# A change to a kernel

A Trainium2 kernel in raw Bass. Each change is traced through the code before it is run; then its result is given, and at the end why.

## The inputs

From the reference program:

~~~python
D_MODEL = 1024
BATCH = 1
SEQ = 256
DEPTH = 1
D_MIX = D_MODEL
HEAD_DIM = 64
SB_HEADS = 8
SB_WIDTH = SB_HEADS * HEAD_DIM
SG_HEADS = 8
SG_WIDTH = SG_HEADS * HEAD_DIM
D_IN = 3 * SB_WIDTH + 2 * SG_WIDTH
CHUNK = 128
Q_BLOCK = 128
N_GROUPS = 4
EXPERTS_PER_GROUP = 8
TOP_K = 2
D_EXPERT = 512
EPS = 1e-6
DA_HEADS = 4
DA_DIM = 64
NSA_HEADS = 8
NSA_GROUPS = 2
NSA_DIM = 64
NSA_CMP_BLOCK = 32
NSA_SEL_BLOCK = 64
NSA_TOPN = 16
NSA_WINDOW = 512
NSA_CMP_HIDDEN = 256
MEM_LEN = 256
CA_HEADS = 4
CA_DIM = 128
PEER_HEADS = 8
PEER_NKEYS = 128
PEER_EXPERTS = PEER_NKEYS * PEER_NKEYS
PEER_DKEY = 256
PEER_TOPK = 16
PEER_CHUNK = 128
DA_QK = DA_HEADS * 2 * DA_DIM
DA_V = DA_HEADS * 2 * DA_DIM
NSA_Q = NSA_HEADS * NSA_DIM
NSA_KV = 6 * NSA_GROUPS * NSA_DIM
NSA_G = NSA_HEADS * 3
IN_SIZES = (DA_QK, DA_QK, DA_V, NSA_Q, NSA_KV, NSA_G, D_MODEL, D_MODEL)
IN_TOTAL = DA_QK * 2 + DA_V + NSA_Q + NSA_KV + NSA_G + 2 * D_MODEL
_drawn_inputs = setup_inputs
def setup_inputs(seed=0):
    out = dict(first_inputs(seed))
    for name, value in second_inputs(seed + 1).items():
        if name != "x":
            out[name + "_2"] = value
    return out
def setup_inputs(seed=0):
    import zlib
    import numpy as np
    out = dict(_drawn_inputs(seed))
    spreads = {}
    factors = {'sg_norm_g': 4.612,
     'b_spatial': 3.265,
     'sb_out_norm_g': 3.105,
     'sg_out_norm_g': 3.976,
     'ffn_norm_g': 2.678,
     'b_router_group': 4.22,
     'b_router_expert': 4.327,
     'norm_mix_2': 4.17,
     'diff_subln_2': 5.756,
     'nsa_cmp_pos_2': 3.514,
     'nsa_ck_w1_2': 2.689,
     'nsa_ck_w2_2': 2.679,
     'norm_cross_2': 8.0,
     'norm_mem_2': 8.0,
     'norm_ffn_2': 45.961,
     'norm_final_2': 8.027}
    for name, (base, spread) in spreads.items():
        noise = np.random.default_rng([zlib.crc32(name.encode()), seed]).standard_normal(out[name].shape)
        drawn = base * np.exp(spread * noise) if base else spread * noise
        out[name] = __import__('jax').numpy.asarray(drawn.astype(out[name].dtype))
    for name, factor in factors.items():
        out[name] = (out[name] * factor).astype(out[name].dtype)
    return out
~~~

## The kernel

This version passes the check below. Parts that the changes do not touch are left out, as marked.

~~~python
from contextlib import ExitStack
import concourse.bass as bass
from concourse import mybir
F32 = mybir.dt.float32
F32R = mybir.dt.float32r
U32 = mybir.dt.uint32
ALU = mybir.AluOpType
ACT = mybir.ActivationFunctionType
AX = mybir.AxisListType.X
EPS = 1e-6
SLOTS = 64
LOWS_BEFORE_SUB = 45
# ... lines 13 to 19 left out
class Steps:
    def __init__(self, sem, names):
        self.sem, self.names, self.count = sem, list(names), 0
        self.value = {n: i + 1 for i, n in enumerate(self.names)}
        assert len(self.value) == len(self.names)
    def up(self, name):
        assert self.names[self.count] == name, (self.names[self.count], name)
        self.count += 1
        return self.sem, 1
    def at(self, name):
        return self.sem, self.value[name]
    def end(self):
        return self.sem, len(self.names)
class Own:
    def __init__(self, sem):
        self.sem, self.count = sem, 0
    def up(self):
        self.count += 1
        return self.sem, 1
    def at(self):
        return self.sem, self.count
class Bump:
    def __init__(self, t, lo, hi):
        self.t, self.at, self.hi = t, lo, hi
# ... lines 44 to 50 left out
def program(nc, x, const, small, rows, w_in, w_sp, w_out, w_r, w_gate, w_up, w_down, mem, w_in2, ck1, ck2,
            w_a, w_b, w_out2, w_cq, w_ckv, w_co, w_pq, subk, peer_u, peer_v, fin2, out):
    with ExitStack() as ctx:
        place = {}
        def sb(name, shape, dt=F32):
            t = ctx.enter_context(nc.sbuf_tensor(name, shape, dt))
            place[name] = nc.sbuf_base - 4 * shape[1]
            return t
        def rounded(name, over, at, n):
            return nc.alloc_sbuf_tensor_at(name, [128, n], F32R, offset=place[over] + 4 * at)
        def sem(name):
            return ctx.enter_context(nc.semaphore(name))
        AR = sb("AR", [128, 8 * 4096])
        Wk = sb("Wk", [128, 9216])
        Hs = sb("Hs", [128, 2 * D])
        XSs = sb("XSs", [128, 2 * D])
        NTs = sb("NTs", [128, 8 * 256])
        CO = sb("CO", [128, sum(NC_CONST.values())])
# ... lines 69 to 74 stand in the diff
        def parts(t, widths):
            at, d = 0, {}
            for k, n in widths.items():
                d[k] = t[:, at:at + n]
                at += n
            return d
        co, sm, rw = parts(CO, NC_CONST), parts(SM, NC_SMALL), parts(RW, NC_ROWS)
        ident = co["ident"]
        H = Hs[:, :].rearrange("p (t d) -> p t d", t=2)
        XS = XSs[:, :].rearrange("p (t d) -> p t d", t=2)
        NT = NTs[:, :].rearrange("p (c t) -> p c t", c=8)
        WR = Wk[:, 8900:9188].rearrange("p (c n) -> p c n", c=8)
        HI = [rounded(f"HI{i}", "AR", (4 + i) * 4096, 4096) for i in range(2)]
        LO = [rounded(f"LO{i}", "AR", i * 4096, 4096) for i in range(4)]
        XHt, XLt = rounded("XH", "XSs", 0, 2048), rounded("XL", "NTs", 0, 2048)
        X2 = tuple(v[:, :].rearrange("p (c t) -> p c t", c=8) for v in (XHt, XLt))
        def P(b, n=1):
            return PSt[:, b * 512:(b + n) * 512]
# ... lines 93 to 99 left out
        ring = [sem(f"ring{i}") for i in range(7)]
# ... lines 101 to 120 left out
        def raw(name):
            s = loads[name][1]
            return AR[:, s * 4096:s * 4096 + 4096] if s < 6 else Wk[:, 4800:8896]
# ... lines 124 to 128 left out
            to = dst.rearrange("p (a n) -> p a n", a=src.shape[1]) if len(src.shape) == 3 else dst
            sp.dma_start(to, src).then_inc(*(arrived(name)[0], 16))
        def high_quarters(act, name, steps, quarters=range(4)):
            act.wait_ge(*arrived(name))
            w, hi = raw(name), HI[loads[name][2]][:, :]
            for k in quarters:
                cs = slice(1024 * k, 1024 * k + 1024)
                act.activation(hi[:, cs], w[:, cs], ACT.Copy).then_inc(*steps.up(f"{name}.{k}"))
        def low_quarters(eng, name, highs, steps, quarters=range(4)):
            w, hi, lo = raw(name), HI[loads[name][2]][:, :], LO[loads[name][1]][:, :]
            for k in quarters:
                cs = slice(1024 * k, 1024 * k + 1024)
                eng.wait_ge(*highs.at(f"{name}.{k}"))
# ... lines 142 to 147 stand in the diff
            mm(pe, o, lh, rh, first, False)
            mm(pe, o, lh, rl, False, False)
            return mm(pe, o, ll, rh, False, last)
        def halves_of(name):
            return (v[:, :].rearrange("p (c n) -> p c n", c=8) for v in (HI[loads[name][2]], LO[loads[name][1]]))
        def turned(pe, name, X, o, m, lows=None, xlows=None, tag=None):
            wh, wl = halves_of(name)
            ms = slice(m * 128, m * 128 + 128)
            for c in range(8):
                if lows and c % 2 == 0:
                    pe.wait_ge(*lows.at(f"{name}.{c // 2}"))
                if xlows and c % 2 == 0:
                    pe.wait_ge(*xlows.at(f"{tag}{c + 1}"))
# ... lines 161 to 194 left out
        def mean(dve, ss, width):
# ... lines 196 to 202 left out
        own, a_own = Own(sem("dve_own")), Own(sem("act_own"))
# ... lines 204 to 206 left out
        ld_x, ld_id, ld_sm, ld_co, ld_rw, ld_wr, ld_ws = (sem(f"ld_{n}") for n in ("x", "id", "sm", "co", "rw", "wr", "ws"))
        a_pe = Steps(sem("a_pe"), ["turn", *fours("q"), *fours("k"), "z0", "z1", "z2", *twos("v"), *twos("g"), *twos("u"),
                                   "sum0", "sum1", "sum2", "space", "pv", "turn2", "r00", "r01", "r10", "r11"])
        a_act = Steps(sem("a_act"), ["sq", "root", "xs0", *eights("x"), *split_steps("in0"), *split_steps("in1"), *fours("q"),
# ... lines 211 to 213 left out
        a_dve = Steps(sem("a_dve"), ["ss", "mean", "rstd", "xs1", *eights("x"), *split_steps("in0"), *split_steps("in1"),
                                     *split_steps("in2"), *split_steps("in4"), "sp0", "sp0m", "sp1", "sp2", "sp2m",
                                     *split_steps("in3"), *split_steps("out0"), "meanv", "rstdv", "vg", "min0", "min2",
                                     "mx0", "mx0u", "mx1", "mx1u", *split_steps("out1"), "meanm", "rstdm", "ms", *eights("m"),
                                     "r00", "r01", "r10", "r11"])
        a_pool = Steps(sem("a_pool"), ["ws"])
        wk = Bump(Wk, 0, 9200)
        w2 = Bump(AR, 6 * 4096, 8 * 4096)
        aq, ak = (wk(1024, "p (m t) -> p m t", m=4) for _ in range(2))
# ... lines 223 to 230 left out
        def mixers_sp(sp):
# ... lines 232 to 234 left out
            load_piece(sp, "in0")
            sp.dma_start(CO[:, 128:], const[:, 128:]).then_inc(ld_co, 16)
            sp.dma_start(RW[:, 0:1536], rows).then_inc(ld_rw, 16)
            sp.dma_start(WR, w_r.rearrange("p (c n) -> p c n", c=8)).then_inc(ld_wr, 16)
            sp.dma_start(WS, w_sp.rearrange("p (h t) -> p h t", h=8)).then_inc(ld_ws, 16)
            load_piece(sp, "in1")
            load_piece(sp, "in2")
            load_piece(sp, "in4")
            sp.wait_ge(*a_pe.at("q3"))
            load_piece(sp, "in3")
            sp.wait_ge(*a_pe.at("k3"))
            load_piece(sp, "out0")
# ... lines 247 to 256 stand in the diff
                turned(pe, "in0", X2, P(m % 2)[:, 0:256], m, *((a_dve, a_dve, "x") if m == 0 else ())).then_inc(*a_pe.up(f"q{m}"))
            for m in range(4):
                if m >= 2:
                    pe.wait_ge(*a_act.at(f"k{m - 2}"))
                turned(pe, "in1", X2, P(2 + m % 2)[:, 0:256], m, *((a_dve,) if m == 0 else ())).then_inc(*a_pe.up(f"k{m}"))
            pe.wait_ge(*a_act.at("k3"))
            for b, (kt, qt) in enumerate(blocks):
                for h in range(8):
                    r = slice(64 * (h % 2), 64 * (h % 2) + 64)
                    o = P(2 * b + h % 2)[:, (h // 2) * 128:(h // 2) * 128 + 128]
                    t = mm(pe, o, ak[r, h // 2, kt * 128:kt * 128 + 128], aq[r, h // 2, qt * 128:qt * 128 + 128], h < 2, False)
                t.then_inc(*a_pe.up(f"z{b}"))
            for name, tag, before in (("in2", "v", None), ("in4", "g", "v"), ("in3", "u", "g")):
# ... lines 270 to 281 left out
            pe.wait_ge(*a_pool.at("ws"))
            pe.wait_ge(*a_dve.at("vg"))
            pe.wait_ge(*a_act.at("u1"))
            for h in range(8):
                o = P(6 + h // 4)[:, (h % 4) * 128:(h % 4) * 128 + 128].rearrange("p (c d) -> p c d", c=2)
                t = mm(pe, o, WS[:, h, :], VG[:, :, h * 64:h * 64 + 64], True, True)
            t.then_inc(*a_pe.up("space"))
            A = T1.rearrange("p (b h t) -> p b h t", b=3, h=8)
            pe.wait_ge(*a_act.at("e2"))
            for h in range(8):
                i = h % 2 * 4 + h // 2
                cs = slice(h * 64, h * 64 + 64)
                mm(pe, P(0)[:, cs], A[:, 0, i, :], AV[:, 0, cs], True, True)
# ... lines 295 to 302 stand in the diff
                           *((a_dve, "m") if j + tt == 0 else ())).then_inc(*a_pe.up(f"r{j}{tt}"))
        def mixers_act(act):
            act.wait_ge(ld_x, 16)
            square_sum(act, H[:, 0, :], XS[:, 0, :], ST[:, 0:1]).then_inc(*a_act.up("sq"))
            act.wait_ge(*a_dve.at("mean"))
            act.activation(ST[:, 0:2], ST[:, 0:2], ACT.Sqrt).then_inc(*a_act.up("root"))
            act.wait_ge(*a_dve.at("rstd"))
            act.activation(XS[:, 0, :], H[:, 0, :], ACT.Copy, scale=ST[:, 0:1]).then_inc(*a_act.up("xs0"))
            act.wait_ge(ld_sm, 16)
            act.wait_ge(*a_pe.at("turn"))
            turn_act(act, X2, sm["g_attn"], a_act, "x")
            high_quarters(act, "in0", a_act)
            high_quarters(act, "in1", a_act)
# ... lines 316 to 358 left out
                    act.activation(l, P(2, 2), ACT.Exp).then_inc(*a_act.up("e1"))
                else:
                    act.wait_ge(*a_dve.at(f"min{b}"))
                    act.activation(l, l, ACT.Exp).then_inc(*a_act.up(f"e{b}"))
            high_quarters(act, "out1", a_act)
            for tt in range(2):
                act.wait_ge(*a_pe.at("pv"))
                square_sum(act, P(tt), SPL[:, 1024 * tt:1024 * tt + 512], ST[:, 8 + tt:9 + tt])
                act.wait_ge(*a_dve.at("mx1u"))
                t = square_sum(act, MX[:, tt, 512:1024], SPL[:, 1024 * tt + 512:1024 * tt + 1024], ST[:, 10 + tt:11 + tt])
            t.then_inc(*a_act.up("sqm"))
            act.wait_ge(*a_dve.at("meanm"))
            act.activation(ST[:, 8:12], ST[:, 8:12], ACT.Sqrt).then_inc(*a_act.up("rootm"))
            act.wait_ge(*a_pe.at("turn2"))
            turn_act(act, X2, sm["g_mix"], a_act, "m")
        def mixers_dve(dve):
            dve.wait_ge(ld_x, 16)
            square_sum_dve(dve, H[:, 1, :], XS[:, 1, :], ST[:, 1:2]).then_inc(*a_dve.up("ss"))
            dve.wait_ge(*a_act.at("sq"))
            dve.wait_ge(*a_dve.at("ss"))
            mean(dve, ST[:, 0:2], D).then_inc(*a_dve.up("mean"))
            dve.wait_ge(*a_act.at("root"))
            dve.reciprocal(ST[:, 0:2], ST[:, 0:2]).then_inc(*a_dve.up("rstd"))
            dve.wait_ge(*a_dve.at("rstd"))
            scaled(dve, XS[:, 1, :], H[:, 1, :], ST[:, 1:2]).then_inc(*a_dve.up("xs1"))
            dve.wait_ge(ld_sm, 16)
            turn_dve(dve, X2, sm["g_attn"], a_act, a_dve, "x")
            for name in ("in0", "in1", "in2", "in4"):
                low_quarters(dve, name, a_act, a_dve)
            dve.wait_ge(ld_co, 16)
            for b, (kt, qt) in enumerate(blocks):
                s = SPL[:, b * 1024:(b + 1) * 1024]
# ... lines 391 to 400 left out
            mean(dve, ST[:, 4:6], 512).then_inc(*a_dve.up("meanv"))
# ... lines 402 to 421 left out
            dve.wait_ge(*a_act.at("sqm"))
            mean(dve, ST[:, 8:12], 512).then_inc(*a_dve.up("meanm"))
            dve.wait_ge(*a_act.at("rootm"))
            dve.reciprocal(ST[:, 8:12], ST[:, 8:12]).then_inc(*a_dve.up("rstdm"))
            dve.wait_ge(*a_dve.at("rstdm"))
            for tt in range(2):
                scaled(dve, MX[:, tt, 0:512], P(tt), ST[:, 8 + tt:9 + tt])
                t = scaled(dve, MX[:, tt, 512:1024], MX[:, tt, 512:1024], ST[:, 10 + tt:11 + tt])
            t.then_inc(*a_dve.up("ms"))
            turn_dve(dve, X2, sm["g_mix"], a_act, a_dve, "m")
            for j in range(2):
                for tt in range(2):
                    h = H[:, tt, j * 512:(j + 1) * 512]
# ... lines 435 to 440 stand in the diff
        first = ["logit", "none", "group", "gmax", "gidx", "gidxf", "ghot", "gneg"]
        second = ["gone", "masked", "picked", "emax", "eidx", "eidxf", "eneg"]
        third = ["eone", "share", "hot0", "hot1", "hots", "chosen", "w0", "w1", "ws", "gates"]
        both = lambda names: [f"{n}{tt}" for n in names for tt in range(2)]
        m_pe_names = [*fours("turn"), *twos("logit"), "rank", *fours("gather0.")]
        m_act_names = ["sq", "root", "xh", *twos("gexp"), *twos("eexp")]
        m_dve_names = ["ss", "mean", "rstd", "xs", *eights("nt"), *both(first), *both(second), *both(third), "rank0", "rank1",
                       "pg0.0", "pg0.1", *eights("x0."), "rest0", "rest1", "most", "flag"]
        for ex in range(32):
            g, k4 = ex // 4, ex % 4
            m_pe_names += [f"gate{ex}", f"up{ex}", *([f"add{ex - 1}"] if ex else []), f"gsum{ex}", f"turned{ex}",
                           *([f"gather{g + 1}.{k4}"] if g < 7 else []), f"y{ex}"]
            m_act_names += [f"silu{ex}", f"hp{ex}", f"ysh{ex}"]
# ... lines 454 to 457 left out
        m_dve_names += ["r00", "r01", "r10", "r11", "ss2", "mean2", "rstd2", "normed"]
        m_pe, m_act, m_dve = Steps(sem("m_pe"), m_pe_names), Steps(sem("m_act"), m_act_names), Steps(sem("m_dve"), m_dve_names)
        m_pool = Steps(sem("m_pool"), ["xl"])
        f_pe, f_act, f_dve = sem("f_pe"), sem("f_act"), sem("f_dve")
        f_ld = [sem(f"f_ld{i}") for i in range(3)]
        wk = Bump(Wk, 0, 4800)
        w2 = Bump(AR, 6 * 4096, 8 * 4096)
        XGH = rounded("XGH", "AR", 6 * 4096 + 6144, 2048)
# ... lines 466 to 491 left out
        YL = rounded("YL", "AR", w2.at, 1024)[:, :].rearrange("p (b n) -> p b n", b=2)
        io = co["iota"]
        def experts_sp(sp):
            sp.wait_ge(*a_pe.at("r11"))
# ... lines 496 to 499 left out
                        sp.wait_ge(*m_pe.at(f"{('gate', 'up', 'y')[j % 3]}{j // 3}"))
                    load_piece(sp, name, 3)
            sp.wait_ge(*m_pe.at("y29"))
            load_piece(sp, "b0")
            sp.wait_ge(*m_pe.at("gate30"))
            load_piece(sp, "b1")
        def gather_pe(pe, g, s):
            b = g % 2
            o = P(7 if g else 4 + s).rearrange("p (c n) -> p c n", c=2)
            for k in range(2):
                for n in range(4):
                    tt = n // 2
# ... lines 512 to 517 stand in the diff
                for k in range(2):
                    for tt in range(2):
# ... lines 520 to 539 stand in the diff
                pe.wait_ge(*m_dve.at(f"ys{ex}"))
                for tt in range(2):
                    for j in range(2):
                        r = slice(64 * j, 64 * j + 64)
                        to = PT2[r, b, tt * 128:tt * 128 + 128]
                        mm(pe, P(2 * tt + j), to, YH[r, b, :], ex == 0, False)
                        t = mm(pe, P(2 * tt + j), to, YL[r, b, :], False, ex == 31)
                t.then_inc(*m_pe.up(f"add{ex}"))
            def gate_of_slots(ex):
                g, k4 = ex // 4, ex % 4
                if ex:
                    pe.wait_ge(*m_dve.at(f"hr{ex - 1}"))
                for tt in range(2):
# ... lines 553 to 598 left out
        def experts_act(act):
            act.wait_ge(*a_dve.at("r11"))
            square_sum(act, H[:, 0, :], XS[:, 0, :], ST[:, 0:1]).then_inc(*m_act.up("sq"))
            act.wait_ge(*m_dve.at("mean"))
# ... lines 603 to 687 left out
        def experts_dve(dve):
            dve.wait_ge(*a_dve.at("r11"))
# ... lines 690 to 692 left out
            mean(dve, ST[:, 0:2], D).then_inc(*m_dve.up("mean"))
# ... lines 694 to 747 left out
        rest_at = Bump(AR, 6 * 4096, 8 * 4096)
# ... lines 749 to 751 left out
        rest_places = [AR[:, 2 * 4096:3 * 4096], AR[:, 3 * 4096:4 * 4096], Wk[:, 4800:8896]]
# ... lines 753 to 765 left out
        def rest_pe(pe):
            with overflowed(pe):
                pe.wait_ge(*m_dve.at("r11"))
# ... lines 769 to 802 left out
        def rest_dve(dve):
            with overflowed(dve):
# ... lines 805 to 811 left out
                dve.wait_ge(*m_dve.at("r11"))
# ... lines 813 to 817 left out
        def first_end_act(act):
            act.wait_ge(*m_dve.at("r11"))
            square_sum(act, H[:, 0, :], XS[:, 0, :], ST[:, 0:1]).then_inc(*m_act.up("sq2"))
            act.wait_ge(*m_dve.at("mean2"))
            act.activation(ST[:, 0:2], ST[:, 0:2], ACT.Sqrt).then_inc(*m_act.up("root2"))
        def first_end_dve(dve):
            dve.wait_ge(*m_dve.at("r11"))
# ... lines 825 to 827 left out
            mean(dve, ST[:, 0:2], D).then_inc(*m_dve.up("mean2"))
# ... lines 829 to 833 left out
            t.then_inc(*m_dve.up("normed"))
# ... lines 835 to 842 left out
        b_dve_names = [*split_steps("b0"), "ss", "mean", "rstd", "xs1", *eights("x"), *split_steps("b1"), "lam0", "lam1",
# ... lines 844 to 848 left out
        for n in range(27):
# ... lines 850 to 855 left out
            if n < 24:
                b_pe_names.append(f"score{n}")
                b_dve_names += [f"dist{n}", f"mx{n}.0", f"mx{n}.1"]
                b_act_names.append(f"soft{n}")
# ... lines 860 to 882 left out
        b_dve_names += ["ssm", "meanm", *split_steps("b7"), "rstdm", "mem", *split_steps("b8"), *split_steps("b9")]
        b_dve_names += [*branch(0, ("sa", "sb", "sx")), *split_steps("kv0"), *eights("m"), *branch(1, ("sa", "sb", "sx")),
                        *split_steps("o20")]
        b_pe, b_act, b_dve = Steps(sem("b_pe"), b_pe_names), Steps(sem("b_act"), b_act_names), Steps(sem("b_dve"), b_dve_names)
        b_pool = Steps(sem("b_pool"), ["kp"])
        ld_c2 = sem("ld_c2")
        wk = Bump(Wk, 0, 9200)
        w2 = Bump(AR, 6 * 4096, 8 * 4096)
        bq, bk, qB, kV = (wk(1024, "p (m t) -> p m t", m=4) for _ in range(4))
# ... lines 892 to 918 left out
        MX2 = tuple(rounded(n, "AR", at, 2048)[:, :].rearrange("p (c t) -> p c t", c=8)
                    for n, at in (("MH", 6 * 4096), ("ML", 6 * 4096 + 2048)))
        junk = AR[:, 6 * 4096:6 * 4096 + 2048].rearrange("p (t d) -> p t d", t=2)
        ld_mem = sem("ld_mem")
        def mixers2_sp(sp):
# ... lines 924 to 926 left out
            sp.wait_ge(*m_dve.at("normed"))
            sp.dma_start(MM, mem.rearrange("(t p) d -> p t d", p=128)).then_inc(ld_mem, 16)
            for name, step in (("b4", b_pe.at("q3")), ("b5", b_pe.at("k3")),
                               ("ck0", b_pe.at("va1")), ("ck1", b_pe.at("qb3")), ("b6", b_pe.at("kv3")), ("b7", b_pe.at("vb1")),
                               ("b8", b_pe.at("cmp")), ("b9", b_pe.at("cmp")), ("wa", b_pe.at("g01")), ("wb", b_pe.at("g11")),
                               ("kv0", b_pe.at("g21")), ("o20", b_pe.at("g31"))):
                sp.wait_ge(*step)
                load_piece(sp, name)
        def score_of(n):
            if n < 8:
                return slice(64 * (n % 2), 64 * (n % 2) + 64), bq, bk, n // 2, n // 2, float(2.0 ** (-2.0 * (n // 2 + 1)))
            j, h = (n - 8) // 8, n % 8
            return slice(64 * (h // 4), 64 * (h // 4) + 64), qB, kV, h % 4, 2 + j, float(2.0 ** -(h + 1.0))
# ... lines 940 to 948 stand in the diff
                turned(pe, "b0", X2, P(m % 2)[:, 0:256], m, *((b_dve, b_dve, "x") if m == 0 else ())).then_inc(*b_pe.up(f"q{m}"))
            for m in range(4):
                if m >= 2:
                    pe.wait_ge(*b_act.at(f"k{m - 2}"))
                turned(pe, "b1", X2, P(2 + m % 2)[:, 0:256], m, *((b_dve,) if m == 0 else ())).then_inc(*b_pe.up(f"k{m}"))
            for tt in range(2):
                tokens(pe, "b2", X2, P(4 + tt), tt, *((b_dve,) if tt == 0 else ())).then_inc(*b_pe.up(f"va{tt}"))
            for name, tag, bank, before in (("b3", "qb", 0, "q"), ("b4", "kv", 2, "k")):
                for m in range(4):
                    pe.wait_ge(*b_act.at(f"{tag}{m - 2}" if m >= 2 else f"{before}{m + 2}"))
                    turned(pe, name, X2, P(bank + m % 2)[:, 0:256], m, *((b_dve,) if m == 0 else ())).then_inc(*b_pe.up(f"{tag}{m}"))
            for tt in range(2):
                tokens(pe, "b5", X2, P(6 + tt)[:, 0:280], tt, *((b_dve,) if tt == 0 else ()), ncol=280).then_inc(*b_pe.up(f"vb{tt}"))
# ... lines 962 to 1027 left out
            for n in range(27):
                if n < 24:
                    r, lq, rk, m, mk, _ = score_of(n)
# ... lines 1031 to 1083 left out
        def mixers2_act(act):
            act.wait_ge(*m_dve.at("normed"))
            act.dma_start(CK2, ck2.rearrange("p (b h n) -> p b h n", b=2, h=2)).then_inc(ld_c2, 16)
            square_sum(act, H[:, 0, :], XS[:, 0, :], ST[:, 0:1]).then_inc(*b_act.up("sq"))
            act.wait_ge(*b_dve.at("mean"))
# ... lines 1089 to 1132 left out
            for n in range(27):
                if n == 26:
                    high_quarters(act, "b6", b_act)
                if n < 24:
# ... lines 1137 to 1140 left out
                    t.then_inc(*b_act.up(f"soft{n}"))
# ... lines 1142 to 1167 left out
            for j in range(4):
# ... lines 1169 to 1172 left out
                if j == 0:
                    act.wait_ge(*b_dve.at("meanm"))
# ... lines 1175 to 1183 left out
        def mixers2_dve(dve):
            dve.wait_ge(*m_dve.at("normed"))
# ... lines 1186 to 1188 left out
            mean(dve, ST[:, 0:2], D).then_inc(*b_dve.up("mean"))
# ... lines 1190 to 1201 left out
            dve.tensor_scalar(lm[:, 4:5], lm[:, 3:4], lm[:, 2:3], -0.2, ALU.subtract, ALU.add).then_inc(*own.up())
            for name in ("b2", "b3", "b4", "b5"):
                low_quarters(dve, name, b_act, b_dve)
            dve.wait_ge(*own.at())
# ... lines 1206 to 1243 left out
            def weights(n):
                if n < 8:
                    dve.wait_ge(*b_act.at(f"soft{n + 1}"))
                    dve.reciprocal(den[:, n:n + 2, :], den[:, n:n + 2, :]).then_inc(*own.up())
                    dve.wait_ge(*own.at())
# ... lines 1249 to 1252 left out
                    t.then_inc(*own.up())
                    dve.wait_ge(*own.at())
# ... lines 1255 to 1258 left out
                else:
                    j, h = (n - 8) // 8, n % 8
                    dve.wait_ge(*b_act.at(f"soft{n}"))
                    dve.reciprocal(den[:, n, :], den[:, n, :]).then_inc(*own.up())
                    dve.wait_ge(*own.at())
# ... lines 1264 to 1269 left out
            for n in range(27):
# ... lines 1271 to 1291 left out
                elif n == 13:
                    dve.wait_ge(*b_act.at("osq1"))
                    mean(dve, ST[:, 16:24], 128).then_inc(*b_dve.up("omean"))
# ... lines 1295 to 1312 left out
            mean(dve, ST[:, 24:26], D).then_inc(*b_dve.up("meanm"))
# ... lines 1314 to 1323 left out
            def branches(tt):
                for j in range(2):
# ... lines 1326 to 1329 left out
                    dve.tensor_tensor(SGB[:, tt, cs], SGB[:, tt, cs], P(6 + j), ALU.mult).then_inc(*b_dve.up(f"sb{tt}{j}"))
                    dve.wait_ge(*b_dve.at(f"sb{tt}{j}"))
# ... lines 1332 to 1340 left out
        c_pe = Steps(sem("c_pe"), [*fours("k"), "turnx", "r00", "r01", "r10", "r11", *twos("v"), "turnz", *fours("q"), "score",
                                   *fours("turnp"), "o0", "o1", "w00", "w01", "w10", "w11"])
        c_act = Steps(sem("c_act"), [*fours("k"), *eights("x"), *split_steps("o21"), *split_steps("kv1"), "sqz", "rootz",
                                     *split_steps("cq"), *twos("v"), *eights("z"), *fours("q"), "soft", *fours("pt"),
                                     "o0", "o1", *split_steps("pq0"), *split_steps("pq1")])
        c_dve = Steps(sem("c_dve"), [*eights("x"), *split_steps("o21"), "r00", "r01", *split_steps("kv1"),
                                     "r10", "r11", "ssz", "meanz", "rstdz", "zs", *split_steps("cq"), *eights("z"),
                                     "max", "negmax", "den", "soft", *split_steps("pq0"), *split_steps("pq1"),
                                     "w00", "w01", "w10", "w11"])
        wk = Bump(Wk, 0, 9200)
        cqT, ckT = (wk(1024, "p (m t) -> p m t", m=4) for _ in range(2))
# ... lines 1352 to 1355 left out
        w2 = Bump(AR, 6 * 4096, 8 * 4096)
# ... lines 1357 to 1359 left out
        def cross_sp(sp):
            for name, step in (("o21", b_pe.at("b11")), ("kv1", b_pe.at("b11")), ("cq", c_pe.at("k3")), ("co", c_pe.at("r01")),
                               ("pq0", c_pe.at("r11")), ("pq1", c_pe.at("v1"))):
                sp.wait_ge(*step)
                load_piece(sp, name)
        def cross_pe(pe):
            for m in range(4):
                if m >= 2:
                    pe.wait_ge(*c_act.at(f"k{m - 2}"))
                turned(pe, "kv0", MX2, P(m % 2)[:, 0:256], m, *((b_dve, b_dve, "m") if m == 0 else ())).then_inc(*c_pe.up(f"k{m}"))
            pe.wait_ge(*b_dve.at("sx11"))
            pe.wait_ge(*c_act.at("k3"))
            turn_pe(pe, XS).then_inc(*c_pe.up("turnx"))
            for j, lows in ((0, b_dve), (1, c_dve)):
                for tt in range(2):
                    tokens(pe, f"o2{j}", X2, P(4 + 2 * j + tt), tt, *((lows,) if tt == 0 else ()),
                           *((c_dve, "x") if j + tt == 0 else ())).then_inc(*c_pe.up(f"r{j}{tt}"))
            for tt in range(2):
                tokens(pe, "kv1", MX2, P(tt), tt, *((c_dve,) if tt == 0 else ())).then_inc(*c_pe.up(f"v{tt}"))
            pe.wait_ge(*c_dve.at("zs"))
            pe.wait_ge(*c_act.at("v1"))
            turn_pe(pe, XS).then_inc(*c_pe.up("turnz"))
            for m in range(4):
                pe.wait_ge(*(c_act.at(f"q{m - 2}") if m >= 2 else c_dve.at("r11")))
                turned(pe, "cq", X2, P(4 + m % 2)[:, 0:256], m, *((c_dve, c_dve, "z") if m == 0 else ())).then_inc(*c_pe.up(f"q{m}"))
            pe.wait_ge(*c_act.at("q3"))
            for tt in range(2):
                for h in range(4):
# ... lines 1388 to 1393 stand in the diff
                    o = P(4 + 2 * m + pair).rearrange("p (h t) -> p h t", h=2)
                    for h in range(2):
                        for tt in range(2):
                            t = tr(pe, o[:, h, tt * 128:tt * 128 + 128], CS4[:, tt, 2 * pair + h, m * 128:m * 128 + 128])
                    t.then_inc(*c_pe.up(f"turnp{2 * m + pair}"))
            pe.wait_ge(*c_act.at("pt3"))
            for h in range(4):
                o = P(h // 2)[:, (h % 2) * 256:(h % 2) * 256 + 256]
                mm(pe, o, CV[:, 0, h * 128:h * 128 + 128], CPT[:, 0, h, :], True, False)
                t = mm(pe, o, CV[:, 1, h * 128:h * 128 + 128], CPT[:, 1, h, :], False, True)
                if h % 2:
                    t.then_inc(*c_pe.up(f"o{h // 2}"))
            pe.wait_ge(*c_act.at("o1"))
# ... lines 1407 to 1412 left out
        def cross_act(act):
            for m in range(4):
                act.wait_ge(*c_pe.at(f"k{m}"))
                act.activation(ckT[:, m, :], P(m % 2)[:, 0:256], ACT.Copy, scale=1.0).then_inc(*c_act.up(f"k{m}"))
            act.wait_ge(*c_pe.at("turnx"))
            turn_act(act, X2, None, c_act, "x")
            high_quarters(act, "o21", c_act)
            act.wait_ge(*c_pe.at("r01"))
            high_quarters(act, "kv1", c_act)
            act.wait_ge(*c_dve.at("r11"))
            square_sum(act, H[:, 0, :], XS[:, 0, :], ST[:, 0:1]).then_inc(*c_act.up("sqz"))
            act.wait_ge(*c_dve.at("meanz"))
            act.activation(ST[:, 0:2], ST[:, 0:2], ACT.Sqrt).then_inc(*c_act.up("rootz"))
            high_quarters(act, "cq", c_act)
            for tt in range(2):
                act.wait_ge(*c_pe.at(f"v{tt}"))
                act.activation(CV[:, tt, :], P(tt), ACT.Copy).then_inc(*c_act.up(f"v{tt}"))
            act.wait_ge(*c_pe.at("turnz"))
            turn_act(act, X2, sm["g_cross"], c_act, "z")
            for m in range(4):
                act.wait_ge(*c_pe.at(f"q{m}"))
                act.activation(cqT[:, m, :], P(4 + m % 2)[:, 0:256], ACT.Copy, scale=1.0).then_inc(*c_act.up(f"q{m}"))
            act.wait_ge(*c_dve.at("negmax"))
# ... lines 1436 to 1438 left out
            t.then_inc(*c_act.up("soft"))
            for m in range(2):
                for pair in range(2):
                    act.wait_ge(*c_pe.at(f"turnp{2 * m + pair}"))
                    act.activation(CPT[:, m, 2 * pair:2 * pair + 2, :], P(4 + 2 * m + pair).rearrange("p (h t) -> p h t", h=2),
                                   ACT.Copy).then_inc(*c_act.up(f"pt{2 * m + pair}"))
            for i in range(2):
                act.wait_ge(*c_pe.at(f"o{i}"))
                act.activation(OT[:, 2 * i:2 * i + 2, :], P(i).rearrange("p (h t) -> p h t", h=2), ACT.Copy).then_inc(*c_act.up(f"o{i}"))
            high_quarters(act, "pq0", c_act)
            high_quarters(act, "pq1", c_act)
        def cross_dve(dve):
            turn_dve(dve, X2, None, c_act, c_dve, "x")
            def residual(j):
                for tt in range(2):
                    h = H[:, tt, j * 512:(j + 1) * 512]
                    dve.wait_ge(*c_pe.at(f"r{j}{tt}"))
                    dve.tensor_tensor(h, P(4 + 2 * j + tt), h, ALU.add).then_inc(*c_dve.up(f"r{j}{tt}"))
            low_quarters(dve, "o21", c_act, c_dve)
            residual(0)
            low_quarters(dve, "kv1", c_act, c_dve)
            residual(1)
            dve.wait_ge(*c_dve.at("r11"))
            square_sum_dve(dve, H[:, 1, :], XS[:, 1, :], ST[:, 1:2]).then_inc(*c_dve.up("ssz"))
            dve.wait_ge(*c_act.at("sqz"))
            dve.wait_ge(*c_dve.at("ssz"))
            mean(dve, ST[:, 0:2], D).then_inc(*c_dve.up("meanz"))
            dve.wait_ge(*c_act.at("rootz"))
            dve.reciprocal(ST[:, 0:2], ST[:, 0:2]).then_inc(*c_dve.up("rstdz"))
            dve.wait_ge(*c_dve.at("rstdz"))
            for tt in range(2):
                t = scaled(dve, XS[:, tt, :], H[:, tt, :], ST[:, tt:tt + 1])
            t.then_inc(*c_dve.up("zs"))
            low_quarters(dve, "cq", c_act, c_dve)
            turn_dve(dve, X2, sm["g_cross"], c_act, c_dve, "z")
            dve.wait_ge(*c_pe.at("score"))
            dve.tensor_reduce(cmx, P(0, 4).rearrange("p (a n) -> p a n", n=256), AX, ALU.max).then_inc(*c_dve.up("max"))
            dve.wait_ge(*c_dve.at("max"))
            scaled(dve, cmx, cmx, -csc).then_inc(*c_dve.up("negmax"))
            dve.wait_ge(*c_act.at("soft"))
            dve.reciprocal(cden, cden).then_inc(*c_dve.up("den"))
            dve.wait_ge(*c_dve.at("den"))
# ... lines 1481 to 1483 left out
            t.then_inc(*c_dve.up("soft"))
            low_quarters(dve, "pq0", c_act, c_dve)
            low_quarters(dve, "pq1", c_act, c_dve)
            for j in range(2):
                for tt in range(2):
                    h = H[:, tt, j * 512:(j + 1) * 512]
                    dve.wait_ge(*c_pe.at(f"w{j}{tt}"))
                    dve.tensor_tensor(h, P(2 + 2 * j + tt), h, ALU.add).then_inc(*c_dve.up(f"w{j}{tt}"))
# ... lines 1492 to 1504 left out
        p_pe = Steps(sem("p_pe"), [*p_pe_names, "t0", "t1", "t2"])
        p_act = Steps(sem("p_act"), [*p_act_names, "exp", "t0", "t1", "t2"])
        p_dve = Steps(sem("p_dve"), ["ss", "mean", "rstd", "xs1", *eights("x"), "ga0", "gc0", "ga1", "gc1", "ga2", "gc2", "sub", "gates"])
        p_pool = Steps(sem("p_pool"), [*split_steps("pq2"), *split_steps("pq3"), "gb0", "gl0", "gm0", "gb1", "gl1", "gm1", "gb2", "gl2", "gm2"])
        ld_sk = sem("ld_sk")
# ... lines 1510 to 1512 left out
        tile_in = [sem(f"tile_in{i}") for i in range(5)]
        t_high, t_low, did = sem("t_high"), sem("t_low"), sem("did")
# ... lines 1515 to 1517 left out
        b1 = Bump(AR, 0, 4096)
        wk = Bump(Wk, 8192, 9216)
        w2 = Bump(AR, 6 * 4096, 8 * 4096)
        I1T, I2T, GTT = (wk(256) for _ in range(3))
# ... lines 1522 to 1531 left out
        S = w2(4096, "p (a n) -> p a n", a=32)
        CA = w2(50 * 16, "p (a n) -> p a n", a=16)
        GA, GB, GC = (w2(1024, "p (t n j) -> p t n j", t=2, j=16) for _ in range(3))
        XH, XL = X2
        by_tt = lambda v: v.rearrange("p (t h) k -> p t h k", t=2)
        tsv, tfv = (v.rearrange("p (t h c) k -> p t h c k", t=2, c=2) for v in (TS, TF))
        spans = ((0, 1), (1, 2), (2, 3), (3, 4), (4, 5), (5, 8), (8, 16))
        def rows_of(v, tt, ui):
            return v[:, tt * 8 + 2 * ui:tt * 8 + 2 * ui + 2, :]
        def four(v):
            return v.rearrange("p (h k) j -> p h k j", h=2)
        def peer_sp(sp):
            for name, step in (("pq2", c_pe.at("q3")), ("pq3", c_pe.at("w11"))):
# ... lines 1545 to 1553 stand in the diff
                if hc >= 4:
                    pe.wait_ge(*p_act.at(f"key{hc - 4}"))
                for tt in range(2):
                    t = mm(pe, P(b)[:, tt * 128:tt * 128 + 128], QP[:, m, tt * 128:tt * 128 + 128], SKS[hc // 8][:, hc % 8, :], True, True)
                t.then_inc(*p_pe.up(f"key{hc}"))
            for ui in range(4):
                lows = c_dve if ui < 2 else p_pool
                for m in range(4):
                    hc = 4 * ui + m
                    if hc >= 4:
                        pe.wait_ge(*p_act.at(f"q{hc - 4}"))
                    turned(pe, f"pq{ui}", X2, P(hc % 4)[:, 0:256], m, *((lows,) if m == 0 else ()),
                           *((p_dve, "x") if hc == 0 else ())).then_inc(*p_pe.up(f"q{hc}"))
# ... lines 1567 to 1571 left out
        def pairs_turned_pe(pe):
            pe.wait_ge(*p_dve.at("gates"))
# ... lines 1574 to 1578 left out
        def peer_act(act):
            act.wait_ge(*c_dve.at("w11"))
# ... lines 1581 to 1583 left out
            act.wait_ge(*p_dve.at("mean"))
            act.activation(ST[:, 0:2], ST[:, 0:2], ACT.Sqrt).then_inc(*p_act.up("root"))
            act.wait_ge(*p_dve.at("rstd"))
# ... lines 1587 to 1613 left out
        def gates_exp_act(act):
            act.wait_ge(*p_dve.at("sub"))
# ... lines 1616 to 1625 left out
        def top16(dve, src, vals, idx, rws, between):
            for k in (0, 8):
                for a in rws:
                    t = dve.max(vals[:, a, k:k + 8], src[:, a, :])
                t.then_inc(*own.up())
                between(dve)
                dve.wait_ge(*own.at())
                for a in rws:
                    t = dve.max_index(idx[:, a, k:k + 8], vals[:, a, k:k + 8], src[:, a, :])
                t.then_inc(*own.up())
                dve.wait_ge(*own.at())
                if k == 0:
                    for a in rws:
                        t = dve.match_replace(src[:, a, :], vals[:, a, 0:8], src[:, a, :], -3e38)
                    t.then_inc(*own.up())
                    between(dve)
                    dve.wait_ge(*own.at())
        def rows_reached(dve, ui):
            hs = slice(2 * ui, 2 * ui + 2)
            dve.tensor_copy(by_tt(BF[:, 0])[:, :, hs, :], by_tt(BJ)[:, :, hs, :]).then_inc(*own.up())
            dve.wait_ge(*own.at())
# ... lines 1647 to 1660 left out
        def columns_hit(dve, ui, between):
# ... lines 1662 to 1665 left out
            dve.tensor_reduce(bq, GA, AX, ALU.add).then_inc(*own.up())
            between(dve)
            dve.wait_ge(*own.at())
            dve.tensor_tensor(bq, pq, bq, ALU.subtract).then_inc(*own.up())
            dve.wait_ge(*own.at())
# ... lines 1671 to 1681 left out
        def peer_dve(dve):
            dve.wait_ge(*c_dve.at("w11"))
            square_sum_dve(dve, H[:, 1, :], XS[:, 1, :], ST[:, 1:2]).then_inc(*p_dve.up("ss"))
            dve.wait_ge(*p_act.at("sq"))
            dve.wait_ge(*p_dve.at("ss"))
            mean(dve, ST[:, 0:2], D).then_inc(*p_dve.up("mean"))
            dve.wait_ge(*p_act.at("root"))
            dve.reciprocal(ST[:, 0:2], ST[:, 0:2]).then_inc(*p_dve.up("rstd"))
            dve.wait_ge(*p_dve.at("rstd"))
            scaled(dve, XS[:, 1, :], H[:, 1, :], ST[:, 1:2]).then_inc(*p_dve.up("xs1"))
            turn_dve(dve, X2, sm["g_peer"], p_act, p_dve, "x")
            for ui in range(4):
# ... lines 1694 to 1717 left out
                t.then_inc(*own.up())
                between(dve)
                dve.wait_ge(*own.at())
                dve.tensor_tensor(dfv[:, :, :, 1:16], tfv[:, :, hs, 0, 1:16], tfv[:, :, hs, 0, 0:15], ALU.subtract)
                dve.tensor_copy(dfv[:, :, :, 0:1], tfv[:, :, hs, 0, 0:1])
                if ui:
                    dve.wait_ge(*p_pool.at(f"gl{ui - 1}"))
                    columns_hit(dve, ui - 1, between).then_inc(*p_dve.up(f"gc{ui - 1}"))
# ... lines 1726 to 1732 left out
                if ui < 3:
                    t.then_inc(*p_dve.up(f"ga{ui}"))
            t.then_inc(*own.up())
            low(dve)
            dve.wait_ge(*own.at())
            row_keys(dve, 3).then_inc(*own.up())
            low(dve)
            row_starts(dve).then_inc(*own.up())
            low(dve)
            dve.wait_ge(*own.at())
            columns_hit(dve, 3, low).then_inc(*own.up())
            low(dve)
            dve.wait_ge(*own.at())
            column_keys(dve, 3).then_inc(*own.up())
            low(dve)
            dve.wait_ge(*own.at())
            second_keys(dve, 3)
            assert lows_made.count == LOWS_BEFORE_SUB, lows_made.count
            dve.tensor_tensor(BG, BS, bc(BS[:, :, 0:1], [128, 16, 16]), ALU.subtract).then_inc(*p_dve.up("sub"))
            for _ in range(3):
                low(dve)
            dve.wait_ge(*p_act.at("exp"))
            dve.tensor_reduce(gs[:, 0, :], BG, AX, ALU.add).then_inc(*own.up())
            dve.wait_ge(*own.at())
            dve.reciprocal(gs[:, 1, :], gs[:, 0, :]).then_inc(*own.up())
            dve.wait_ge(*own.at())
            dve.tensor_tensor(BG, BG, bc(gs[:, 1, :].unsqueeze(2), [128, 16, 16]), ALU.mult).then_inc(*p_dve.up("gates"))
        def peer_pool(pool):
            low_quarters(pool, "pq2", p_act, p_pool)
            low_quarters(pool, "pq3", p_act, p_pool)
            for ui in range(4):
                if ui:
                    pool.wait_ge(*p_dve.at(f"gc{ui - 1}"))
                    column_keys(pool, ui - 1).then_inc(*p_pool.up(f"gm{ui - 1}"))
                if ui < 3:
                    pool.wait_ge(*p_dve.at(f"ga{ui}"))
# ... lines 1769 to 1778 left out
        C = AR[:, :].rearrange("p (t n) -> p t n", t=256)
        g_out, g_in = [sem(f"g_out{i}") for i in range(3)], [sem(f"g_in{i}") for i in range(7)]
        ld_fin, st_out = sem("ld_fin"), sem("st_out")
        pairs, marks_v, marks_p, stored = (sem(n) for n in ("pairs", "marks_v", "marks_p", "stored"))
        gelu_done, gated, w_high, w_low = (sem(n) for n in ("gelu_done", "gated", "w_high", "w_low"))
        e_act, e_dve = Steps(sem("e_act"), ["sq", "root"]), Steps(sem("e_dve"), ["h", "ss", "mean", "rstd", "out"])
# ... lines 1785 to 1808 left out
            def up(i):
                o = P(4 + i % 4)[:, 0:256]
                pe.wait_ge(t_low, i + 1)
                if i < 4:
                    pe.wait_ge(*p_act.at(f"key{12 + i}"))
                else:
                    pe.wait_ge(gelu_done, i - 3)
                for c in range(8):
                    cs = slice(c * 128, c * 128 + 128)
                    t = three(pe, o, TH[:, i % 3, cs], TL[:, i % 5, cs], XH[:, c, :], XL[:, c, :], c == 0, c == 7)
                t.then_inc(did, 1)
# ... lines 1820 to 1848 left out
        def dense_act(act):
# ... lines 1850 to 1877 left out
            act.wait_ge(*e_dve.at("mean"))
# ... lines 1879 to 1881 left out
        def dense_dve(dve):
# ... lines 1883 to 1912 left out
            mean(dve, ST[:, 0:2], D).then_inc(*e_dve.up("mean"))
# ... lines 1914 to 1931 left out
        with nc.Block() as block:
            @block.sync
            def _(sp):
# ... lines 1935 to 1942 left out
            def _(pe):
# ... lines 1944 to 1951 left out
            def _(act):
# ... lines 1953 to 1961 left out
            def _(dve):
# ... lines 1963 to 1971 left out
            def _(pool):
# ... lines 1973 to 1977 left out
def constants():
# ... lines 1979 to 1999 left out
    bd = np.zeros((128, 512))
    bd[:64] = (hc // 8) == (np.arange(512)[None, :] // 64)
    d["bd"] = bd
    es = np.zeros((128, 64))
# ... lines 2004 to 2012 left out
def layout(i):
# ... lines 2014 to 2035 left out
    kvb = np.concatenate([kv[:, 3, 0], kv[:, 3, 1], kv[:, 5, 0], kv[:, 5, 1], gb, np.zeros((1024, 232), w2.dtype)], 1)
# ... lines 2037 to 2068 left out
~~~

## The check

Each version is built for the chip and then run in the instruction-level simulator with its race detector on. The run must end, and the outputs must be finite and agree with the reference within bounds. A version can fail by a data race, a semaphore race, a deadlock, NaN or inf, wrong values, a read of memory that it has not written, or a refusal by the build. The simulator fills memory that was never written with NaN and refuses most reads of bytes that still belong to an earlier tile.

## Change 1, to the kernel above

~~~diff
--- before.py
+++ after.py
@@ -69,6 +69,7 @@
         SM = sb("SM", [128, sum(NC_SMALL.values())])
         RW = sb("RW", [128, 2048])
         ST = sb("ST", [128, 64])
+        WMt = sb("WM", [128, 256], F32R)
         X8 = ctx.enter_context(nc.sbuf_tensor("X8", [128, 2, 2, 8], U32))
         FL = ctx.enter_context(nc.sbuf_tensor("FL", [128, 1], mybir.dt.int32))
         PSt = ctx.enter_context(nc.psum_tensor("PS", [128, 8 * 512], F32))
@@ -142,6 +143,10 @@
                 eng.tensor_tensor(lo[:, cs], w[:, cs], hi[:, cs].bitcast(F32), ALU.subtract).then_inc(*steps.up(f"{name}.{k}"))
         def mm(pe, o, l, r, start, stop):
             return pe.matmul(o, l, r, start=start, stop=stop, skip_group_check=True)
+        wm_set = sem("wm_set")
+        def spare(pe, b, n):
+            for _ in range(n):
+                mm(pe, P(b)[:, 0:256], WMt[:, 0:128], WMt[:, :], True, True)
         def tr(pe, o, i, n=128):
             return pe.transpose(o, i, ident[0:n, 0:n])
         def three(pe, o, lh, ll, rh, rl, first, last):
@@ -247,10 +252,17 @@
             sp.wait_ge(*a_pe.at("v1"))
             load_piece(sp, "out1")
         def mixers_pe(pe):
+            pe.wait_ge(wm_set, 1)
+            spare(pe, 6, 36)
+            pe.wait_ge(*a_dve.at("mean"))
+            spare(pe, 6, 16)
             pe.wait_ge(ld_id, 16)
             pe.wait_ge(*a_act.at("xs0"))
             pe.wait_ge(*a_dve.at("xs1"))
             turn_pe(pe, XS).then_inc(*a_pe.up("turn"))
+            spare(pe, 6, 12)
+            pe.wait_ge(*a_act.at("x7"))
+            spare(pe, 6, 14)
             for m in range(4):
                 if m >= 2:
                     pe.wait_ge(*a_act.at(f"q{m - 2}"))
@@ -295,8 +307,12 @@
                 mm(pe, P(1)[:, cs], A[:, 1, i, :], AV[:, 0, cs], True, False)
                 t = mm(pe, P(1)[:, cs], A[:, 2, i, :], AV[:, 1, cs], False, True)
             t.then_inc(*a_pe.up("pv"))
+            spare(pe, 3, 16)
+            pe.wait_ge(*a_dve.at("meanm"))
+            spare(pe, 3, 24)
             pe.wait_ge(*a_dve.at("ms"))
             turn_pe(pe, MX).then_inc(*a_pe.up("turn2"))
+            spare(pe, 7, 8)
             for j in range(2):
                 for tt in range(2):
                     tokens(pe, f"out{j}", X2, P(4 + 2 * j + tt), tt, *((a_dve,) if tt == 0 else ()),
@@ -435,6 +451,7 @@
                     dve.wait_ge(*a_pe.at(f"r{j}{tt}"))
                     dve.tensor_tensor(h, P(4 + 2 * j + tt), h, ALU.add).then_inc(*a_dve.up(f"r{j}{tt}"))
         def mixers_pool(pool):
+            pool.memset(WMt[:, :], 0.0).then_inc(wm_set, 1)
             pool.wait_ge(ld_ws, 16)
             pool.wait_ge(ld_co, 16)
             pool.tensor_tensor(WS, WS, bc(co["tri"].unsqueeze(1), [128, 8, 128]), ALU.mult).then_inc(*a_pool.up("ws"))
@@ -512,6 +529,9 @@
                     t = mm(pe, o[:, k, :], halves[n % 2][:, tt, (2 * s + k) * 128:(2 * s + k) * 128 + 128], PG[:, b, tt, :], n == 0, n == 3)
             t.then_inc(*m_pe.up(f"gather{g}.{s}"))
         def experts_pe(pe):
+            spare(pe, 3, 12)
+            pe.wait_ge(*m_dve.at("mean"))
+            spare(pe, 3, 16)
             pe.wait_ge(*m_dve.at("xs"))
             for pair in range(4):
                 bank = P(pair).rearrange("p (c t) -> p c t", c=2)
@@ -520,20 +540,28 @@
                         t = tr(pe, bank[:, k, tt * 128:(tt + 1) * 128], XS[:, tt, (2 * pair + k) * 128:(2 * pair + k) * 128 + 128])
                 t.then_inc(*m_pe.up(f"turn{pair}"))
             pe.wait_ge(ld_wr, 16)
+            spare(pe, 6, 8)
             pe.wait_ge(*m_dve.at("nt7"))
             for tt in range(2):
                 matvec(pe, P(tt)[:, 0:36], lambda c: NT[:, c, tt * 128:tt * 128 + 128], lambda c: WR[:, c, :], 8).then_inc(
                     *m_pe.up(f"logit{tt}"))
+            spare(pe, 6, 12)
+            pe.wait_ge(*m_dve.at("gone1"))
+            spare(pe, 6, 14)
+            pe.wait_ge(*m_dve.at("eone1"))
+            spare(pe, 6, 10)
             pe.wait_ge(*m_dve.at("gates1"))
             mm(pe, P(0)[:, 0:32], co["m01"], SL[:, 0, :], True, True)
             mm(pe, P(0)[:, 32:64], co["one"], SL[:, 0, :], True, False)
             mm(pe, P(0)[:, 32:64], co["m01"], SL[:, 1, :], False, True)
             mm(pe, P(0)[:, 64:96], co["one"], SL[:, 0, :], True, False)
             mm(pe, P(0)[:, 64:96], co["one"], SL[:, 1, :], False, True).then_inc(*m_pe.up("rank"))
+            spare(pe, 3, 10)
             pe.wait_ge(*m_dve.at("pg0.1"))
             pe.wait_ge(*m_pool.at("xl"))
             for s in range(4):
                 gather_pe(pe, 0, s)
+            spare(pe, 3, 8)
             pe.wait_ge(*m_dve.at("flag"))
             def add(ex):
                 b = ex % 2
@@ -940,9 +968,18 @@
         def turn_bank(m):
             return 2 + (m // 2 if m < 8 else m) % 2
         def mixers2_pe(pe):
+            pe.wait_ge(*m_dve.at("r11"))
+            spare(pe, 5, 12)
+            pe.wait_ge(*m_dve.at("mean2"))
+            spare(pe, 5, 20)
+            pe.wait_ge(*m_dve.at("normed"))
+            spare(pe, 5, 12)
+            pe.wait_ge(*b_dve.at("mean"))
+            spare(pe, 5, 14)
             pe.wait_ge(*b_act.at("xs0"))
             pe.wait_ge(*b_dve.at("xs1"))
             turn_pe(pe, XS).then_inc(*b_pe.up("turn"))
+            spare(pe, 5, 8)
             for m in range(4):
                 if m >= 2:
                     pe.wait_ge(*b_act.at(f"q{m - 2}"))
@@ -1388,6 +1425,11 @@
                     t = mm(pe, P(2 * tt + h // 2)[:, (h % 2) * 256:(h % 2) * 256 + 256], cqT[:, h, tt * 128:tt * 128 + 128],
                            ckT[:, h, :], True, True)
             t.then_inc(*c_pe.up("score"))
+            spare(pe, 7, 16)
+            pe.wait_ge(*c_dve.at("negmax"))
+            spare(pe, 7, 28)
+            pe.wait_ge(*c_act.at("soft"))
+            spare(pe, 7, 8)
             pe.wait_ge(*c_dve.at("soft"))
             for m in range(2):
                 for pair in range(2):
@@ -1545,9 +1587,13 @@
                 sp.wait_ge(*step)
                 load_piece(sp, name)
         def peer_pe(pe):
+            spare(pe, 7, 12)
+            pe.wait_ge(*p_dve.at("mean"))
+            spare(pe, 7, 16)
             pe.wait_ge(*p_act.at("xs0"))
             pe.wait_ge(*p_dve.at("xs1"))
             turn_pe(pe, XS).then_inc(*p_pe.up("turn"))
+            spare(pe, 7, 8)
             def keys(hc):
                 m, b = hc % 4, 4 + hc % 4
                 pe.wait_ge(*p_act.at(f"q{hc}"))
~~~

### Trace

1. Hunks in order.
- `WMt = sb("WM", [128, 256], F32R)`: 1024 bytes per partition of new SBUF.
- `wm_set`, and `spare(pe, b, n)`: n matmuls WM by WM into columns 0:256 of bank b, with `start` and `stop` true.
- `mixers_pe` start: wait `wm_set`, bank 6 x36, wait `a_dve` "mean", x16, then after "turn" x12, wait `a_act` "x7", x14.
- After "pv": bank 3 x16, wait `a_dve` "meanm", x24; after "turn2" bank 7 x8.
- `mixers_pool`: `pool.memset(WMt[:, :], 0.0).then_inc(wm_set, 1)`.
- `experts_pe`: bank 3 x12, wait `m_dve` "mean", x16; bank 6 x8, x12, x14, x10 with waits on "gone1" and "eone1"; bank 3 x10 after "rank" and x8 after the gathers.
- `mixers2_pe`: bank 5 x12, x20, x12, x14, x8 with waits on `m_dve` "r11", "mean2", "normed" and `b_dve` "mean".
- `cross_pe`: bank 7 x16, x28, x8 with waits on `c_dve` "negmax" and `c_act` "soft".
- `peer_pe`: bank 7 x12, x16, x8 with a wait on `p_dve` "mean".

2. Is the operand written and legal? GpSimd writes all 128 x 256 elements of WM, under that name and dtype. The first instruction of `mixers_pe` is `pe.wait_ge(wm_set, 1)`, and the increment rides on the memset. GpSimd touches SBUF here, not PSUM. The stationary slice is 128 columns, the moving one 256, and the output is 256 fp32 = 1024 bytes, inside a 2 KiB bank. Both operands are F32R, as are the `HI` and `LO` weights. Products are zero, so no NaN arises. No other line writes WM; the printed `rounded` views sit at offsets taken from `place` of AR, XSs and NTs.

3. Space. Printed tensors are AR 131072, Wk 36864, Hs, XSs and NTs 8192 each, RW 8192 and ST 256 bytes: 200960. D is 1024. The usable 208 KiB is about 212,800, leaving about 11,900 for CO, SM, X8, FL and WM. The widths in CO and SM are left out, so the total cannot be formed; WM takes 1024 of it.

4. Which banks does `turn_pe` use? Its body is left out. `cross_pe` waits `c_act` "k3" before "turnx" and "v1" before "turnz"; k and v both live in banks 0 and 1. The turn in `experts_pe` is printed as `P(pair)`, banks 0 to 3. Eight 256-column chunks fill four banks. The evidence points to banks 0 to 3, so the spare matmuls behind a turn (banks 6, 7, 5 and 7) would not meet the ACT and DVE reads of the turn.

5. First mixer. Bank 6 has no earlier reader. "mean" on DVE needs `a_act` "sq" and "ss", neither needing PE. "x7" on ACT needs "turn", already issued ahead of the wait, and precedes the "q" steps. No cycle. Later users of bank 6 come after on the PE queue, whose matmuls the Trainium skill gives as completing in program order.

6. Bank 3 after "pv". Could e1's `act.activation(l, P(2, 2), ACT.Exp)`, which reads banks 2 and 3, still be running? PE waited `a_act.at("e2")` before the pv matmuls. ACT is strict FIFO and the printed loop raises e1 or e{b} per block on one counted semaphore, so e2 covers e1. The pv results are in banks 0 and 1, and those are what `square_sum(act, P(tt), ...)` and the "ms" scaling read. Bank 3 is idle until "turn2". "meanm" needs "sqm", which needs "pv", already signalled. This closes.

7. Bank 7 after "turn2". The "space" matmuls put heads 4 to 7 there. The readers are the left-out mx steps on DVE, listed as "mx0" to "mx1u" before "meanm" and "ms" in `a_dve`; `pe.wait_ge(*a_dve.at("ms"))` stands before "turn2". ACT's earlier "u" reads are covered by the "u1" wait. The next printed writer is token group r11, on PE itself.

8. `experts_pe` opens on bank 3 with no wait. Is a "turn2" read pending? The out0 tokens pass `a_dve, "m"`; as in `turned`, PE waits for m1, m3, m5 and m7 (c = 0, 2, 4, 6). `turn_dve` receives `a_act` as well as `a_dve`, so by its arguments a low follows its ACT high; its body is left out, but the low parts feed the same matmuls as the highs. Having passed m7, PE may write bank 3. The residual reads for r00 to r11 use banks 4 to 7, not 3.

9. Bank 6 in the router. The DVE read of `P(6)` for r10 precedes `a_dve` "r11"; `experts_dve` begins with that wait and PE has waited `m_dve` "xs". The logits are in banks 0 and 1. `gone1`, `eone1` and `gates1` appear in that order in `m_dve_names`, after the logits, and "rank" is signalled only after gates1, which does not precede itself. No cycle.

10. Bank 3 after "rank". Its turn data is consumed by the "nt" steps, and "nt7" was waited for. The accumulation `mm(pe, P(2 * tt + j), ..., ex == 0, False)` opens bank 3 only at expert 0, inside the loop. The last spare of 8 stands before `pe.wait_ge(*m_dve.at("flag"))`, hence before that group opens. A later `start` in this bank would have cleared bits over the zero region and lost a partial sum, as the Trainium skill warns; none is inserted between add0 and add31.

11. `mixers2_pe` on bank 5. The earlier wait there was for `xs0` and `xs1`; now writing starts at `m_dve` "r11". The final residual follows add31, which waits `ys31`, and that depends on the expert's hidden and output stages. The normal path therefore has its bank readers behind it. The optional `rest_*` path sits under `overflowed`, also beginning at "r11"; its final PSUM readers and banks are left out. If that branch is taken and reads bank 5 last, "r11" would not order it. Printed lines do not settle this. For the untaken branch it closes.

12. Waits there: `mean2` and `normed` come from ACT and DVE after "r11". `b_dve` "mean" follows split b0, whose load waits for "y29". All are PE steps already issued. "va1" writes bank 5 later, from PE.

13. Cross. Bank 7's last readers are the DVE residual r11, waited before the "cq" matmuls through `c_dve.at("r11")`, and the sb products, covered by "sx11". Scores occupy banks 0 to 3, which DVE and ACT read meanwhile. "negmax" follows "score"; `c_act` "soft" follows "negmax"; `c_dve` "soft" follows both. turnp3 writes bank 7 only afterwards.

14. Peer. The last reader of bank 7 is ACT's pt3 copy, and `pe.wait_ge(*c_act.at("pt3"))` came before the o matmuls. The w groups use banks 2 to 5. `p_dve` "mean" needs w11, signalled before. The key matmul for hc = 3 uses bank 7 later on PE. Closed.

15. Semaphores. `wm_set` has a single increment and a single wait. Every other added wait is a second look at a counted value that rises monotonically, and no `Steps.up` is added, so the name asserts hold.

16. Weighing. No printed line gives a certain fault. The remaining doubts are the unseen turn banks, the unseen overflow branch and the SBUF total. The riskiest access is bank 3 after "pv", closed by `pe.wait_ge(*a_act.at("e2"))`. The forecast is a pass.

Verdict before the run: it passes the check (chance of passing: 84 in 100).

### Result

The version was refused by the build.

~~~text
AssertionError: memset: ap has dtype dt.float32r, which MEMSET cannot write (the compiler back end fails NEFF generation with NCC_IXCG864, an ISA check); memset a float32 bitcast of the access pattern instead, ap.bitcast(dt.float32), which fills it with the constant's float32 bits (a float32r matmul truncates the low 12 mantissa bits of whatever the tile holds)
  line 2112, in kernel: program(nc, **args)
  line 2017, in program: @block.gpsimd
  line 2019, in _: mixers_pool(pool)
  line 454, in mixers_pool: pool.memset(WMt[:, :], 0.0).then_inc(wm_set, 1)
~~~

## Trying a fix

The build refuses `pool.memset(WMt[:, :], 0.0).then_inc(wm_set, 1)` at line 454, reached from `mixers_pool(pool)`: the access pattern has dtype float32r, which MEMSET cannot write. The change sets this off by two lines together: `WMt = sb("WM", [128, 256], F32R)` gives the tile that dtype, and the new memset writes it as it stands. Step 2 of the trace took the F32R write for legal and asked only whether the matmul operands agree. A repair can fill the same 128 x 256 elements under a dtype that the memset may write, while `spare` still reads F32R. Zero has the same bits, all clear, in both dtypes, so truncated low mantissa bits lose nothing. Bitcasting at the memset does this, as `hi[:, cs].bitcast(F32)` already does for a read; declaring the tile F32 would need casts at both matmul operands. No other printed memset writes an F32R tile.

~~~diff
--- before.py
+++ after.py
@@ -452,5 +452,5 @@
                     dve.tensor_tensor(h, P(4 + 2 * j + tt), h, ALU.add).then_inc(*a_dve.up(f"r{j}{tt}"))
         def mixers_pool(pool):
-            pool.memset(WMt[:, :], 0.0).then_inc(wm_set, 1)
+            pool.memset(WMt[:, :].bitcast(F32), 0.0).then_inc(wm_set, 1)
             pool.wait_ge(ld_ws, 16)
             pool.wait_ge(ld_co, 16)
~~~

The memset now writes float32 zeros over the same bytes, and its increment of `wm_set` is unchanged, so the refusal should go. No count or space changes. The build stopped early, so a later fault may have been hidden: a checker may object to F32R operands whose writer was float32, and the left-out turn banks and overflow branch could still race with the spare writes to banks 3, 5, 6 and 7. These doubts lower the chance, though a pass remains likelier. Chance of passing: 70 in 100.

The patched version passed the check.

The run confirms that the bitcast removes the refusal and that no second fault stopped the check; the patched version was not run on a chip. The patch cures the fault: the same 128 x 256 elements get the intended zeros, and `spare` still reads them as F32R. It adds no wait, and every spare matmul and the Pool placement stay. The forecast's doubts about the turn banks and the overflow branch rest on left-out lines.

## Why change 1 failed

The deciding rule comes from the build's message: a memset may not write an access pattern of dtype float32r. Neither the zero constant nor the engine is the objection. Before the change no printed line ran a memset on a float32r view; the printed writes to `HI` and `LO` come from `activation` and `tensor_tensor`. The refusal came while `mixers_pool` was being traced, so the first run tested no race, wait or value of the new matmuls.

On a chip. The build refuses this version, so no program exists and nothing reaches a chip.

The trace in hindsight. Step 2 went wrong. It asked "Is the operand written and legal?" and answered with "GpSimd writes all 128 x 256 elements of WM, under that name and dtype", then tested F32R only as a matmul operand. It assumed without checking that MEMSET accepts float32r as output.

The printed code gave a reason to look: where the subtract reads `hi` as plain fp32 it says `.bitcast(F32)`, while the new memset names `WMt` with no bitcast.

Step 16's "No printed line gives a certain fault" falls with it. The sum of 200960 bytes in step 3 recounts correctly. The doubts of steps 4 and 11, and part of step 8, rest on left-out lines. The patched version keeps those spare matmuls and passed the check, though that pass does not show whether the overflow branch of step 11 was taken. It also keeps WM, so the space question is answered for the build.

To carry over. When a change adds a tile in float32r, check the output dtype of the instruction that fills it as well as the matmul that reads it: this build refuses a `memset` of a float32r access pattern.
